# A change to a kernel

A Trainium2 kernel in raw Bass. Each change is traced through the code before it is run; then its result is given, and at the end why.

## The inputs

From the reference program:

~~~python
D_MODEL = 1024
BATCH = 1
SEQ = 512
DEPTH = 2
DIFF_HEADS = 4
DIFF_QK_DIM = 32
DIFF_V_DIM = 64
MLA_HEADS = 6
MLA_Q_RANK = 256
MLA_KV_RANK = 128
MLA_NOPE_DIM = 64
MLA_ROPE_DIM = 32
MLA_V_DIM = 64
DIL_HEADS = 6
DIL_HEAD_DIM = 64
DIL_PAIRS = ((128, 1), (512, 4), (2048, 16))
BAND_BLOCK = 64
Q_BLOCK = 128
ROPE_THETA = 10000.0
A_QK_WIDTH = DIFF_HEADS * 2 * DIFF_QK_DIM
A_WIDTH = DIFF_HEADS * DIFF_V_DIM
B_WIDTH = MLA_HEADS * MLA_V_DIM
C_WIDTH = DIL_HEADS * DIL_HEAD_DIM
MIX_WIDTH = A_WIDTH + B_WIDTH + C_WIDTH
IN_WIDTH = 2 * A_QK_WIDTH + A_WIDTH + MLA_Q_RANK + MLA_KV_RANK + MLA_ROPE_DIM + 3 * C_WIDTH
PEER_HEADS = 8
PEER_N_KEYS = 128
PEER_N_EXPERTS = PEER_N_KEYS * PEER_N_KEYS
PEER_QUERY_DIM = 256
PEER_HALF_DIM = PEER_QUERY_DIM // 2
PEER_TOPK = 16
PEER_CHUNK = 128
DEEPNORM_ALPHA = (2 * DEPTH) ** 0.25
DEEPNORM_BETA = (8 * DEPTH) ** -0.25
LN_EPS = 1e-5
NEG_INF = -1e30
kernel_name = 'hybrid_diff_mla_dilated_peer_encoder'
def setup_inputs(seed: int = 0) -> dict:
    key = jax.random.key(seed)
    ks = jax.random.split(key, 17)
    def nrm(k, shape, scale):
        return jax.random.normal(k, shape, jnp.float32) * scale
    L = DEPTH
    return {
        'x': nrm(ks[0], (BATCH, SEQ, D_MODEL), 1.0),
        'w_in': nrm(ks[1], (L, D_MODEL, IN_WIDTH), D_MODEL ** -0.5),
        'diff_lambda': nrm(ks[2], (L, 4, DIFF_QK_DIM), 0.1),
        'diff_subln_g': 1.0 + nrm(ks[3], (L, DIFF_V_DIM), 0.02),
        'mla_q_norm_g': 1.0 + nrm(ks[4], (L, MLA_Q_RANK), 0.02),
        'mla_kv_norm_g': 1.0 + nrm(ks[5], (L, MLA_KV_RANK), 0.02),
        'mla_w_uq': nrm(ks[6], (L, MLA_Q_RANK, MLA_HEADS * (MLA_NOPE_DIM + MLA_ROPE_DIM)), MLA_Q_RANK ** -0.5),
        'mla_w_ukv': nrm(ks[7], (L, MLA_KV_RANK, MLA_HEADS * (MLA_NOPE_DIM + MLA_V_DIM)), MLA_KV_RANK ** -0.5),
        'w_o': nrm(ks[8], (L, MIX_WIDTH, D_MODEL), MIX_WIDTH ** -0.5 * DEEPNORM_BETA),
        'ln1_g': 1.0 + nrm(ks[9], (L, D_MODEL), 0.02),
        'ln1_b': nrm(ks[10], (L, D_MODEL), 0.02),
        'peer_w_q': nrm(ks[11], (L, D_MODEL, PEER_HEADS * PEER_QUERY_DIM), D_MODEL ** -0.5),
        'peer_sub_keys': nrm(ks[12], (L, PEER_HEADS, 2, PEER_N_KEYS, PEER_HALF_DIM), PEER_HALF_DIM ** -0.5),
        'peer_u': nrm(ks[13], (L, PEER_N_EXPERTS, D_MODEL), D_MODEL ** -0.5),
        'peer_v': nrm(ks[14], (L, PEER_N_EXPERTS, D_MODEL), DEEPNORM_BETA),
        'ln2_g': 1.0 + nrm(ks[15], (L, D_MODEL), 0.02),
        'ln2_b': nrm(ks[16], (L, D_MODEL), 0.02),
    }
def setup_inputs(seed=0):
    import zlib
    import numpy as np
    out = dict(_drawn_inputs(seed))
    spreads = {}
    factors = {'diff_subln_g': 2.941, 'mla_q_norm_g': 5.79, 'mla_kv_norm_g': 5.149}
    for name, (base, spread) in spreads.items():
        noise = np.random.default_rng([zlib.crc32(name.encode()), seed]).standard_normal(out[name].shape)
        drawn = base * np.exp(spread * noise) if base else spread * noise
        out[name] = __import__('jax').numpy.asarray(drawn.astype(out[name].dtype))
    for name, factor in factors.items():
        out[name] = (out[name] * factor).astype(out[name].dtype)
    return out
~~~

## The kernel

This version passes the check below. Parts that the changes do not touch are left out, as marked.

~~~python
import math
from contextlib import ExitStack
import numpy as np
import concourse.bass as bass
from concourse import mybir
F32 = mybir.dt.float32
F32R = mybir.dt.float32r
U32 = mybir.dt.uint32
BF16 = mybir.dt.bfloat16
ALU = mybir.AluOpType
ACT = mybir.ActivationFunctionType
AX_X = mybir.AxisListType.X
ds = bass.ds
P = 128
L = 2
T = 512
D = 1024
TB = T // P
DC = D // P
# ... lines 20 to 23 left out
A_W, C_W = AH * ADV, CH * CDK
# ... lines 25 to 28 left out
COL_C = COL_KR + BROPE
IN_W = COL_C + 3 * C_W
UQ_W = BH * (BNOPE + BROPE)
UKV_W = BH * (BNOPE + BV)
PH, NK, TOPK = 8, 128, 16
NEXP = NK * NK
ALPHA = (2 * L) ** 0.25
LN_EPS = 1e-5
IN_G, IN_N = 8, IN_W // 8
O_G, O_N = 4, D // 4
W_PER = IN_G + O_G
JA, JB, JC = 2 * AH, BH, CH
JOBS = JA + JB + JC
DK = BNOPE + BROPE
VD = 64
MAPS = JOBS * TB
QB = 2 * PH
# ... lines 46 to 60 stand in the diff
NEG = -3.0e38
MASK_W = T + 3 * P
class Steps:
    def __init__(self, eng, sem):
        self.eng, self.sem, self.base, self.n = eng, sem, 0, 0
    def at(self, base):
        self.base, self.n = base, 0
    def done(self, ins):
        ins.then_inc(self.sem, 1)
        self.n += 1
    def wait(self):
        self.eng.wait_ge(self.sem, self.base + self.n)
    def wait_apart(self, waited):
        self.wait()
        self.eng.sem_inc(waited, 1)
def build(nc, a, out):
    ctx = ExitStack()
    base = (nc.sbuf_base + 63) // 64 * 64
    limit = nc.sbuf_usable_end
    class Region:
        def __init__(self, start):
            self.start, self.end = start, start
        def tile(self, name, shape, dt):
            size = int(np.prod(shape[1:])) * (2 if dt == BF16 else 4)
            t = nc.alloc_sbuf_tensor_at(name, list(shape), dt, offset=self.end)
            self.end += (size + 63) // 64 * 64
            assert self.end <= limit, (name, self.end, limit)
            return t
    keep = Region(base)
    x_tok = keep.tile("x_tok", [P, TB, D], F32)
    t_hi = keep.tile("t_hi", [P, DC, T], F32R)
    t_lo = keep.tile("t_lo", [P, DC, T], F32R)
    ident = keep.tile("ident", [P, P], F32)
    iota = keep.tile("iota", [P, P], F32)
# ... lines 95 to 109 left out
    mean_var = keep.tile("mean_var", [P, TB, 2], F32)
    ln_dev = keep.tile("ln_dev", [P, TB], F32)
    ln_inv = keep.tile("ln_inv", [P, TB], F32)
# ... lines 113 to 118 stand in the diff
    ln_rows = nc.alloc_sbuf_tensor_at("ln_rows", [P, 2, D], F32, offset=att.end)
    ln_rows_at = att.end
# ... lines 121 to 154 left out
    o_q = kv_b[:].rearrange("p t d -> p (t d)")[:, 0:TB * A_W].rearrange("p (t h d) -> p t h d", t=TB, h=AH)
    pr = Region(keep.end)
# ... lines 157 to 163 stand in the diff
    scores = pr.tile("scores", [P, UNITS, 2, NK], F32)
    tk = Region(pr.end)
    opt16 = tk.tile("opt16", [P, 2, TOPK, TOPK], BF16)
    wk = tk.tile("wk", [P, 2, NK], F32)
    wk2 = tk.tile("wk2", [P, 2, NK], F32)
    v16 = tk.tile("v16", [P, 2, TOPK], F32)
    x16 = tk.tile("x16", [P, 2, TOPK], U32)
    x16f = tk.tile("x16f", [P, 2, TOPK], F32)
    cand = tk.tile("cand", [P, TOPK, TOPK], F32)
    cand2 = tk.tile("cand2", [P, TOPK * TOPK], F32)
    c16 = tk.tile("c16", [P, TOPK], F32)
    ci = tk.tile("ci", [P, TOPK], U32)
    cab = tk.tile("cab", [P, 2, TOPK], U32)
    cabf = tk.tile("cabf", [P, 2, TOPK], BF16)
    eq = tk.tile("eq", [P, 2, TOPK, TOPK], F32)
    c_all = tk.tile("c_all", [P, UNITS, TOPK], F32)
    i_all = tk.tile("i_all", [P, 2, UNITS * TOPK], F32)
# ... lines 181 to 204 stand in the diff
    consts_set = sem("consts_set")
    s_lay = sem("s_lay")
    s_keys, s_ln = sem("s_keys"), sem("s_ln")
    s_wraw = [sem(f"s_wraw{s}") for s in range(2)]
    s_straw = [sem(f"s_straw{s}") for s in range(2)]
    s_gh = [sem(f"s_gh{s}") for s in range(2)]
    s_hst = [sem(f"s_hst{s}") for s in range(2)]
    s_gst = [sem(f"s_gst{s}") for s in range(2)]
    s_out = sem("s_out")
    tr_ps, tr_hi, tr_lo = sem("tr_ps"), sem("tr_hi"), sem("tr_lo")
# ... lines 215 to 223 left out
    lam_s, lam_e = sem("lam_s"), sem("lam_e")
    ln_var, ln_sd, ln_scaled, ln_norm, ln_done, ln_tail = (sem(n) for n in (
        "ln_var", "ln_sd", "ln_scaled", "ln_norm", "ln_done", "ln_tail"))
    st_h, st_used = sem("st_h"), sem("st_used")
    st_l = [sem(f"st_l{s}") for s in range(2)]
    pq_ready, sc_ps, sc_ev = sem("pq_ready"), sem("sc_ps"), sem("sc_ev")
    warm_done, gelu_done = sem("warm_done"), sem("gelu_done")
# ... lines 231 to 237 stand in the diff
    dve_step, pool_step = sem("dve_step"), sem("pool_step")
    def parts_of(g):
# ... lines 240 to 242 left out
    def _(sp):
        for dst, src in ((x_tok[:], a["x"]), (ident[:], a["ident"]), (iota[:], a["iota"])):
            sp.dma_start(dst, src).then_inc(s_x, 16)
        with sp.Fori(0, L) as l:
            sp.wait_ge(st_used, ST_PER * l + PRIME)
            def w_load(n, s, src):
                sp.wait_ge(wc_lo, W_PER * l + n + 1)
                sp.dma_start(w_raw[:, s, 0:src.shape[1]], src).then_inc(s_wraw[s], 16)
            for s in range(2):
                w_load(s, s, a["w_in"][l, s])
# ... lines 253 to 286 left out
            with sp.Fori(0, EB // 2 - 2) as i:
                for s in range(2):
                    gelu_store(i, s)
                    st_load(i + QB // 2 + 2, s, a["peer_u"][l, 2 * i + 4 + s])
            for s in range(2):
# ... lines 292 to 305 stand in the diff
                sp.sem_inc(waited, 1)
            with sp.Fori(1, EB // 2) as i:
# ... lines 308 to 310 left out
        sp.wait_ge(ln_done, LN_D * 2 * L + LN_D)
        sp.wait_ge(ln_tail, 2 * L + 1)
# ... lines 313 to 315 left out
    def _(pool):
        step = Steps(pool, pool_step)
# ... lines 318 to 322 left out
        per = n_a * JA + 4 + n_b * JB + 2 + n_c * JC + n_mix + 2
        with pool.Fori(0, L) as l:
# ... lines 325 to 434 left out
            def norm_tail(u):
                xs = x_tok[:, TB - 1]
# ... lines 437 to 441 left out
                nc.gpsimd.tensor_tensor(xs, xs, ln_rows[:, 1], ALU.add).then_inc(ln_tail, 1)
            norm_tail(0)
            def rest_block(m, s):
                pool.wait_ge(st_h, ST_PER * l + 2 * m + s + 1)
                nc.gpsimd.tensor_tensor(st_lo[:, s].rearrange("p c f -> p (c f)"), st_raw[:, s],
                                        st_hi[:, s].rearrange("p c f -> p (c f)").bitcast(F32),
# ... lines 448 to 461 stand in the diff
        act.sem_inc(q_ev, PRIME)
        act.sem_inc(pt_act, 1)
        act.sem_inc(s_exp, PRIME)
        act.sem_inc(pj_act, 2 * PRIME)
        act.sem_inc(gelu_done, PRIME)
        act.sem_inc(sc_ev, PRIME)
# ... lines 468 to 473 left out
        with act.Fori(0, L) as l:
# ... lines 475 to 553 left out
            def round_block(m, s):
                act.wait_ge(s_straw[s], (ST_PER // 2 * l + m + 1) * 16)
                act.wait_ge(st_used, ST_PER * l + 2 * m + s + 1)
                nc.scalar.copy(st_hi[:, s].rearrange("p c f -> p (c f)"), st_raw[:, s]).then_inc(st_h, 1)
            round_block(0, 0)
            def deviation(u):
# ... lines 560 to 562 left out
                nc.scalar.activation(x_tok[:, TB - 1], x_tok[:, TB - 1], ACT.Identity, bias=ln_shift[:, TB - 1:TB],
                                     scale=ln_inv[:, TB - 1:TB]).then_inc(ln_norm, 1)
            deviation(0)
            round_chunks(2)
            def keep_query(f, s):
                act.wait_ge(st_used, ST_PER * l + f + 1 + PRIME)
                nc.scalar.copy(pq[:, s], ps[:, s]).then_inc(pq_ready, 1)
            def keep_scores(f, s):
                act.wait_ge(sc_ps, QB * l + f + 1)
                dst = scores[:].rearrange("p (t h) k n -> p t (h k) n", t=TB)[:, :, ds(f, 1), :]
                nc.scalar.copy(dst, ps[:, 2 + s].rearrange("p (t o n) -> p t o n", t=TB, o=1)).then_inc(sc_ev, 1)
            def gelu(m, s):
# ... lines 575 to 581 stand in the diff
                round_block(i + 1, 0)
                keep_query(2 * i + 1, 1)
                keep_scores(2 * i, 0)
                keep_scores(2 * i + 1, 1)
            def load_table(n):
# ... lines 587 to 624 stand in the diff
                with act.Fori(0, BODIES) as q:
                    stage_body(2 * w2 + 1, 1, q, True)
                with act.Fori(0, BODIES) as q:
                    stage_body(2 * w2 + 2, 0, q, True)
# ... lines 629 to 635 stand in the diff
                act.wait_ge(wt_f, EB * l + b + 1 + PRIME)
                act.wait_ge(st_used, ST_PER * l + QB + EB + b + 1)
                nc.scalar.copy(wt_hi[:, s], w_f[:, s]).then_inc(wt_h, 1)
# ... lines 639 to 646 left out
    def _(dve):
        step = Steps(dve, dve_step)
        dve.sem_inc(pj_dve, 2 * PRIME)
        dve.sem_inc(k_ev, PRIME)
        dve.sem_inc(pt_dve, 1)
        dve.sem_inc(s_min, PRIME)
        dve.sem_inc(o_ev, PRIME)
# ... lines 654 to 664 stand in the diff
                for c in range(DC):
                    dve.wait_ge(tr_hi, DC * (3 * l + u) + c + 1)
                    nc.vector.tensor_tensor(t_lo[:, c], ps[:, c], t_hi[:, c].bitcast(F32),
                                            ALU.subtract).then_inc(tr_lo, 1)
            def rest_block(n):
                dve.wait_ge(st_h, ST_PER * l + n + 1)
                nc.vector.tensor_tensor(st_lo[:, 0].rearrange("p c f -> p (c f)"), st_raw[:, 0],
                                        st_hi[:, 0].rearrange("p c f -> p (c f)").bitcast(F32),
                                        ALU.subtract).then_inc(st_l[0], 1)
# ... lines 674 to 808 left out
            def layer_norm(u, at, last):
# ... lines 810 to 821 left out
                for tb in range(LN_D):
                    xs = x_tok[:, tb]
# ... lines 824 to 826 left out
                for tb in range(LN_D):
                    xs = x_tok[:, tb]
                    nc.vector.scalar_tensor_tensor(out=xs, in0=xs, scalar=ln_inv[:, tb:tb + 1], in1=ln_rows[:, 1],
                                                   op0=ALU.mult, op1=ALU.add).then_inc(ln_done, 1)
                assert step.n == n_ln
            layer_norm(0, at, last)
# ... lines 833 to 841 stand in the diff
            dve.sem_inc(waited, 1)
            def top16(sets):
                for values, idx, spare, src in sets:
                    step.done(nc.vector.max(values[:, 0:8], src))
                step.wait_apart(waited)
                for values, idx, spare, src in sets:
                    step.done(nc.vector.max_index(idx[:, 0:8], values[:, 0:8], src))
                    step.done(nc.vector.match_replace(spare, values[:, 0:8], src, NEG))
                step.wait_apart(waited)
                for values, idx, spare, src in sets:
                    step.done(nc.vector.max(values[:, 8:16], spare))
# ... lines 853 to 873 stand in the diff
                step.done(nc.vector.tensor_copy(cabf[:].rearrange("p a b -> p (a b)"),
                                                cab[:].rearrange("p a b -> p (a b)")))
                step.wait()
                ab = "p a b c -> p (a b) c"
                step.done(nc.vector.tensor_tensor(
# ... lines 879 to 892 stand in the diff
            nc.vector.tensor_tensor(c_all[:], c_all[:], c_top[:].unsqueeze(2).to_broadcast([P, UNITS, TOPK]),
                                    ALU.subtract).then_inc(gate_sub, 1)
            dve.wait_ge(gate_exp, l + 1)
            step.done(nc.vector.tensor_reduce(z_all[:, 0], e_all[:], AX_X, ALU.add))
            step.wait()
            step.done(nc.vector.reciprocal(z_all[:, 1], z_all[:, 0]))
# ... lines 899 to 951 stand in the diff
                    for half in range(2):
                        last = row_stats(tb - 1, half)
            layer_norm(1, at, last)
    @block.tensor
    def _(pe):
        pe.sem_inc(pj_ps, PRIME * TB)
        pe.sem_inc(qk_tr, PRIME)
# ... lines 959 to 965 stand in the diff
            nc.tensor.matmul(dst, lhs[0], rhs[0], start=first, stop=False)
            nc.tensor.matmul(dst, lhs[0], rhs[1], start=False, stop=False)
            return nc.tensor.matmul(dst, lhs[1], rhs[0], start=False, stop=last)
        with pe.Fori(0, L) as l:
            def turn(src, norms=None):
                for tb in range(TB):
# ... lines 972 to 975 left out
                    for c in range(DC):
                        last = nc.tensor.transpose(ps[:, c, tb * P:(tb + 1) * P], src[:, tb, c * P:(c + 1) * P],
# ... lines 978 to 1108 left out
            for k in range(O_G):
                if k >= 2:
                    pe.wait_ge(pj_res, TB * (O_G * l + k - 1))
# ... lines 1112 to 1123 stand in the diff
                pe.wait_ge(pq_ready, QB * l + f + 1)
                pe.wait_ge(sc_ev, QB * l + f + 1)
                for tb in range(TB):
                    rows = slice(tb * P, (tb + 1) * P)
                    last = nc.tensor.matmul(ps[:, 2 + s, tb * NK:(tb + 1) * NK], pq[:, s, rows],
                                            keys[:, ds(f, 1)].rearrange("p o n -> p (o n)"), start=True, stop=True)
# ... lines 1130 to 1136 stand in the diff
            with pe.Fori(1, QB // 2) as i:
# ... lines 1138 to 1172 stand in the diff
                pe.wait_ge(st_l[s], ST_PER // 2 * l + (QB + EB) // 2 + i + 1 + 1)
# ... lines 1174 to 1187 stand in the diff
                for s in range(2):
                    gather(i, s)
# ... lines 1190 to 1192 left out
def rope_table(width):
    half = width // 2
# ... lines 1195 to 1204 left out
def kernel(**inputs):
# ... lines 1206 to 1214 left out
    arrays = {
        "x": x["x"].reshape(TB, P, D).transpose(1, 0, 2),
        "ident": np.eye(P, dtype=np.float32),
        "iota": np.tile(np.arange(P, dtype=np.float32), (P, 1)),
# ... lines 1219 to 1225 left out
        "ln1": np.stack([x["ln1_g"], x["ln1_b"]], 1), "ln2": np.stack([x["ln2_g"], x["ln2_b"]], 1),
        "peer_w_q": columns(x["peer_w_q"], QB),
# ... lines 1228 to 1233 stand in the diff
    aps = {k[3:]: nc.dram_tensor(k, v.shape, mybir.dt.from_np(v.dtype), kind="ExternalInput").ap()
           for k, v in arrays.items()}
# ... lines 1236 to 1239 left out
~~~

## The check

Each version is built for the chip and then run in the instruction-level simulator with its race detector on. The run must end, and the outputs must be finite and agree with the reference within bounds. A version can fail by a data race, a semaphore race, a deadlock, NaN or inf, wrong values, a read of memory that it has not written, or a refusal by the build. The simulator fills memory that was never written with NaN and refuses most reads of bytes that still belong to an earlier tile.

## Change 1, to the kernel above

~~~diff
--- before.py
+++ after.py
@@ -46,15 +46,26 @@
 EB = NEXP // P
 ST_PER = QB + 2 * EB
 UNITS = TB * PH
-WIN, WIN_T = 8, T // 8
+SLOTS = PH * TOPK
+DB = TB - 1
+TN = T - P
+URING, VRING = 8, 4
+SPARSE_U0 = PH
+SPARSE_UN = SLOTS // URING
+ZONE_R, ZONE_B0, ZONE_BN = 4, 16, 18
+WIN, WIN_T = 6, TN // 6
 GRP = 4
 RING = 4
-BODY_T = 16
+OH_T = 16
+OH_G = OH_T // GRP
+BODY_T = 32
 GROUPS = BODY_T // GRP
 BODIES = WIN_T // BODY_T
+STORES = 2 * BODIES
 WIN_D = WIN // 2 - 1
 T_D = 2 * WIN_D * WIN_T
-assert IN_G * IN_N == IN_W and 2 * UNITS + 2 * WIN * BODIES == EB
+PRE = EB // 2 - WIN * BODIES
+assert IN_G * IN_N == IN_W and SPARSE_U0 + SPARSE_UN <= UNITS and EB == SLOTS
 PRIME = 2
 LN_D = TB - 1
 BIG = 1.0e30
@@ -113,6 +124,7 @@
     ln_shift = keep.tile("ln_shift", [P, TB], F32)
     eps = keep.tile("eps", [P, 1], F32)
     warm = keep.tile("warm", [P, 1], F32)
+    e_base = keep.tile("e_base", [P, 1], F32)
     att = Region(keep.end)
     h = att.tile("h", [P, TB, IN_W], F32)
     w_raw = att.tile("w_raw", [P, 2, DC * IN_N], F32)
@@ -157,7 +169,7 @@
     st_raw = pr.tile("st_raw", [P, 2, DC * P], F32)
     st_hi = pr.tile("st_hi", [P, 2, DC, P], F32R)
     st_lo = pr.tile("st_lo", [P, 2, DC, P], F32R)
-    h_out = pr.tile("h_out", [P, 2, T], F32)
+    h_out = pr.tile("h_out", [P, 2, TN], F32)
     shared = pr.end
     keys = pr.tile("keys", [P, QB, NK], F32)
     pq = pr.tile("pq", [P, 2, T], F32)
@@ -181,24 +193,36 @@
     e_all = tk.tile("e_all", [P, UNITS, TOPK], F32)
     c_top = tk.tile("c_top", [P, UNITS], F32)
     z_all = tk.tile("z_all", [P, 2, UNITS], F32)
+    sp_r = Region(tk.end)
+    idx_f = sp_r.tile("idx_f", [P, SLOTS], F32)
+    idx = sp_r.tile("idx", [P, SLOTS], U32)
+    idx_u = sp_r.tile("idx_u", [P, 2, URING], U32)
+    idx_v = sp_r.tile("idx_v", [P, 2, VRING], U32)
+    dot_8 = sp_r.tile("dot_8", [P, URING], F32)
+    dots = sp_r.tile("dots", [P, SLOTS], F32)
+    w_sp = sp_r.tile("w_sp", [P, SLOTS], F32)
     gb = Region(shared)
-    i_t = gb.tile("i_t", [P, 2, T], F32)
-    g_t = gb.tile("g_t", [P, T], F32)
-    oh_2 = gb.tile("oh_2", [P, BODY_T, P], F32)
-    oh_1 = gb.tile("oh_1", [P, BODY_T, P], F32)
-    iota_ps_bank, eq_bank = 6, 7
+    i_t = gb.tile("i_t", [P, 2, TN], F32)
+    g_t = gb.tile("g_t", [P, TN], F32)
+    oh_2 = gb.tile("oh_2", [P, OH_T, P], F32)
+    oh_1 = gb.tile("oh_1", [P, OH_T, P], F32)
+    iota_ps_bank = 6
+    vr = Region(shared)
+    v_row = vr.tile("v_row", [P, VRING, D], F32)
     vp = Region(ln_rows_at + 2 * D * 4)
     g_in = vp.tile("g_in", [P, 2, T_D], F32)
-    h_in = vp.tile("h_in", [P, 2, T], F32)
-    w_f = vp.tile("w_f", [P, 2, T], F32)
-    wt_hi = vp.tile("wt_hi", [P, 2, T], F32R)
-    wt_lo = vp.tile("wt_lo", [P, 2, T], F32R)
+    h_in = vp.tile("h_in", [P, 2, TN], F32)
+    w_f = vp.tile("w_f", [P, 2, TN], F32)
+    wt_hi = vp.tile("wt_hi", [P, 2, TN], F32R)
+    wt_lo = vp.tile("wt_lo", [P, 2, TN], F32R)
     ga = Region((limit - 2 * NK * WIN_T * 4) // 64 * 64)
     g_stage = ga.tile("g_stage", [P, 2, NK, WIN_T], F32)
-    assert vp.end <= ga.start and gb.end <= ln_rows_at + 2 * D * 4
+    u_at = (limit - URING * D * 4) // 64 * 64
+    u_row = nc.alloc_sbuf_tensor_at("u_row", [P, URING, D], F32, offset=u_at)
+    assert max(vp.end, sp_r.end) <= ga.start and vp.end <= tk.end and max(gb.end, vr.end) <= ln_rows_at and tk.end <= u_at
     ps = ctx.enter_context(nc.psum_tensor("ps", [P, 8, 512], F32))
     gates_d = nc.dram_tensor("gates_d", [EB, P, T_D], F32, kind="Internal").ap()
-    gelu_d = nc.dram_tensor("gelu_d", [EB, P, T], F32, kind="Internal").ap()
+    gelu_d = nc.dram_tensor("gelu_d", [EB, P, TN], F32, kind="Internal").ap()
     def sem(name):
         return ctx.enter_context(nc.semaphore(name))
     s_x = sem("s_x")
@@ -231,7 +255,11 @@
     gate_sub, gate_exp, gate_ready, sel_tr, sel_act = (sem(n) for n in (
         "gate_sub", "gate_exp", "gate_ready", "sel_tr", "sel_act"))
     oh_ready, g_tok, g_ev = sem("oh_ready"), sem("g_tok"), sem("g_ev")
-    eq_ready = sem("eq_ready")
+    idx_u_set, idx_v_set = sem("idx_u_set"), sem("idx_v_set")
+    idx_ready, u_dot, dots_kept, h_sp = sem("idx_ready"), sem("u_dot"), sem("dots_kept"), sem("h_sp")
+    w_ready, v_acc = sem("w_ready"), sem("v_acc")
+    s_urow = [sem(f"s_urow{r}") for r in range(URING)]
+    s_vrow = [sem(f"s_vrow{r}") for r in range(VRING)]
     wt_f, wt_h, wt_l = sem("wt_f"), sem("wt_h"), sem("wt_l")
     v_rows, ffn_done = sem("v_rows"), sem("ffn_done")
     waited = sem("waited")
@@ -292,14 +320,14 @@
                 gelu_store(EB // 2 - 2, s)
                 st_load((QB + EB) // 2, s, a["peer_v"][l, s])
             for s in range(2):
-                sp.wait_ge(s_gst[s], 16 * (BODIES * WIN_D * (l + 1) + 1))
+                sp.wait_ge(s_gst[s], 16 * (STORES * WIN_D * (l + 1) + 1))
                 sp.wait_ge(s_hst[s], 16 * (EB // 2 * l + 1 + 1))
                 sp.sem_inc(waited, 1)
             for s in range(2):
                 gated_load(0, s)
             for s in range(2):
                 gelu_store(EB // 2 - 1, s)
-            sp.wait_ge(g_tok, T // GRP * (l + 1) + GROUPS)
+            sp.wait_ge(g_tok, TN // GRP * (l + 1) + OH_G)
             sp.dma_start(ln_rows[:], a["ln2"][l].partition_broadcast(P)).then_inc(s_ln, 16)
             for s in range(2):
                 sp.wait_ge(s_hst[s], 16 * (EB // 2 * (l + 1) + 1))
@@ -448,14 +476,76 @@
                                         ALU.subtract).then_inc(st_l[s], 1)
             with pool.Fori(0, QB // 2 + 1) as m:
                 rest_block(m, 1)
-            with pool.Fori(QB // 2 + 1, QB // 2 + UNITS + 2) as m:
+            with pool.Fori(QB // 2 + 1, QB // 2 + ZONE_B0 // 2) as m:
                 for s in range(2):
                     rest_block(m, s)
-            with pool.Fori(QB // 2 + UNITS + 2, (QB + EB) // 2 + 1) as m:
+            def gather_rows(dst, number, table, landed):
+                nc.gpsimd.indirect_dma_start(
+                    out=dst, out_offset=None, in_=table,
+                    in_offset=bass.IndirectOffsetOnAxis(ap=number, axis=0)).then_inc(landed, 16)
+            def round_u(j, half, first=False):
+                nc.gpsimd.tensor_copy(idx_u[:, half], idx[:, ds(URING * j, URING)]).then_inc(idx_u_set, 1)
+                pool.wait_ge(idx_u_set, SPARSE_UN * l + j + 1)
+                pool.sem_inc(waited, 1)
+                for k in range(URING):
+                    if not first:
+                        pool.wait_ge(u_dot, SLOTS * l + URING * (j - 1) + k + 1)
+                        pool.sem_inc(waited, 1)
+                    gather_rows(u_row[:, k], idx_u[:, half, k:k + 1], a["peer_ur"], s_urow[k])
+                    yield k
+            def zone(z, rounds, done):
+                for r in rounds:
+                    for k in round_u(ZONE_R * z + r, r % 2):
+                        while done * ZONE_R * URING < (URING * r + k + 1) * ZONE_BN - ZONE_BN // 2:
+                            rest_block(z * (ZONE_BN // 2) + QB // 2 + (ZONE_B0 + done) // 2, done % 2)
+                            done += 1
+                assert done == ZONE_BN
+            pool.wait_ge(idx_ready, l + 1)
+            pool.sem_inc(waited, 1)
+            for k in round_u(0, 0, first=True):
+                pass
+            done = 0
+            while done * ZONE_R < ZONE_BN:
+                rest_block(QB // 2 + (ZONE_B0 + done) // 2, done % 2)
+                done += 1
+            zone(0, range(1, ZONE_R), done)
+            with pool.Fori(1, SPARSE_UN // ZONE_R) as z:
+                zone(z, range(ZONE_R), 0)
+            with pool.Fori(QB // 2 + (ZONE_B0 + SPARSE_UN // ZONE_R * ZONE_BN) // 2, (QB + EB) // 2 + 1) as m:
                 for s in range(2):
                     rest_block(m, s)
-            with pool.Fori((QB + EB) // 2 + 1, ST_PER // 2) as m:
-                rest_block(m, 1)
+            v_rows_all = a["peer_v"].rearrange("l b p d -> (l b p) d")
+            def numbers_v(g, half):
+                nc.gpsimd.tensor_copy(idx_v[:, half], idx[:, ds(VRING * g, VRING)]).then_inc(idx_v_set, 1)
+                pool.wait_ge(idx_v_set, SLOTS // VRING * l + g + 1)
+                pool.sem_inc(waited, 1)
+            def gather_v(g, half, k, first=False):
+                if not first:
+                    pool.wait_ge(v_acc, SLOTS * l + VRING * (g - 1) + k + 1)
+                    pool.sem_inc(waited, 1)
+                gather_rows(v_row[:, k], idx_v[:, half, k:k + 1], v_rows_all, s_vrow[k])
+            def rest_value(i, o):
+                if o % 4 != 0:
+                    rest_block(4 * i + (QB + EB) // 2 + (o + 2) // 2, o % 2)
+            pool.wait_ge(g_tok, TN // GRP * (l + 1) + OH_G)
+            pool.sem_inc(waited, 1)
+            numbers_v(0, 0)
+            for k in range(VRING):
+                gather_v(0, 0, k, first=True)
+            with pool.Fori(0, EB // 8 - 1) as i:
+                for part in range(2):
+                    g = 2 * i + 1 + part
+                    numbers_v(g, 1 - part)
+                    for k in range(VRING):
+                        rest_value(i, 4 * part + k)
+                        gather_v(g, 1 - part, k)
+            last_i = EB // 8 - 1
+            numbers_v(2 * last_i + 1, 1)
+            for k in range(VRING):
+                rest_value(last_i, k)
+                gather_v(2 * last_i + 1, 1, k)
+            rest_value(last_i, VRING)
+            rest_value(last_i, VRING + 1)
             norm_tail(1)
     @block.scalar
     def _(act):
@@ -575,7 +665,7 @@
                 b = 2 * m + s
                 act.wait_ge(st_used, ST_PER * l + QB + b + 1 + PRIME)
                 act.wait_ge(s_hst[s], (EB // 2 * l + m + 1) * 16)
-                nc.scalar.activation(h_out[:, s], ps[:, s], ACT.Gelu).then_inc(gelu_done, 1)
+                nc.scalar.activation(h_out[:, s], ps[:, s, 0:TN], ACT.Gelu).then_inc(gelu_done, 1)
             with act.Fori(0, QB // 2) as i:
                 round_block(i, 1)
                 keep_query(2 * i, 0)
@@ -587,38 +677,42 @@
                 act.wait_ge(warm_done, EB // 2 * l + n + 1)
                 nc.scalar.activation(warm[:], eps[:], ACT.Gelu).then_inc(warm_done, 1)
             round_block(QB // 2, 1)
-            with act.Fori(0, UNITS) as i:
+            with act.Fori(0, PRE) as i:
                 load_table(i)
                 for s in range(2):
                     gelu(i, s)
                     round_block(i + QB // 2 + 1, s)
+            act.wait_ge(dots_kept, SPARSE_UN * (l + 1))
+            nc.scalar.activation(dots[:], dots[:], ACT.Gelu).then_inc(h_sp, 1)
             act.wait_ge(gate_sub, l + 1)
             nc.scalar.activation(e_all[:], c_all[:], ACT.Exp).then_inc(gate_exp, 1)
-            load_table(UNITS)
-            gelu(UNITS, 0)
-            round_block(UNITS + QB // 2 + 1, 0)
+            load_table(PRE)
+            gelu(PRE, 0)
+            round_block(PRE + QB // 2 + 1, 0)
             for k in range(3):
                 act.wait_ge(sel_tr, 3 * l + k + 1)
-                nc.scalar.copy(g_t[:] if k == 2 else i_t[:, k], ps[:, 5 + k]).then_inc(sel_act, 1)
-            gelu(UNITS, 1)
-            round_block(UNITS + QB // 2 + 1, 1)
+                nc.scalar.copy(g_t[:] if k == 2 else i_t[:, k], ps[:, 5 + k, 0:TN]).then_inc(sel_act, 1)
+            gelu(PRE, 1)
+            round_block(PRE + QB // 2 + 1, 1)
             def keep_gates(sw, q, body, g):
-                act.wait_ge(g_tok, T // GRP * l + GROUPS * body + g + 1 + GROUPS)
+                act.wait_ge(g_tok, TN // GRP * l + GROUPS * body + g + 1 + OH_G)
                 nc.scalar.copy(g_stage[:, sw, :, ds(q * BODY_T + GRP * g, GRP)], parts_of(g)).then_inc(g_ev, 1)
             def stage_body(w, sw, q, store):
                 body = w * BODIES + q
-                load_table(body + UNITS + 1)
+                load_table(body + PRE + 1)
                 if store:
-                    n_q = NK // BODIES
-                    act.wait_ge(g_ev, T // GRP * l + WIN_T // GRP * w + RING)
-                    act.dma_start(gates_d[ds(q * n_q, n_q), :, ds(w * WIN_T - WIN_T, WIN_T)].rearrange("n p t -> p n t"),
-                                  g_stage[:, 1 - sw, ds(q * n_q, n_q)]).then_inc(s_gst[1 - sw], 16)
-                act.wait_ge(s_gst[sw], (BODIES * (WIN_D * l + (w - sw) // 2) + 1) * 16)
+                    n_q = NK // STORES
+                    act.wait_ge(g_ev, TN // GRP * l + WIN_T // GRP * w + RING)
+                    for part in range(2):
+                        n0 = q * 2 * n_q + part * n_q
+                        act.dma_start(gates_d[ds(n0, n_q), :, ds(w * WIN_T - WIN_T, WIN_T)].rearrange("n p t -> p n t"),
+                                      g_stage[:, 1 - sw, ds(n0, n_q)]).then_inc(s_gst[1 - sw], 16)
+                act.wait_ge(s_gst[sw], (STORES * (WIN_D * l + (w - sw) // 2) + 1) * 16)
                 for s in range(2):
                     for g in range(s * GROUPS // 2, (s + 1) * GROUPS // 2):
                         keep_gates(sw, q, body, g)
-                    gelu(body + UNITS + 1, s)
-                    round_block(body + UNITS + QB // 2 + 2, s)
+                    gelu(body + PRE + 1, s)
+                    round_block(body + PRE + QB // 2 + 2, s)
             with act.Fori(0, BODIES) as q:
                 stage_body(0, 0, q, False)
             with act.Fori(0, WIN_D) as w2:
@@ -629,7 +723,7 @@
             with act.Fori(0, BODIES - 1) as q:
                 stage_body(WIN - 1, 1, q, False)
             for g in range(GROUPS):
-                act.wait_ge(g_tok, T // GRP * (l + 1) - GROUPS + g + 1 + GROUPS)
+                act.wait_ge(g_tok, TN // GRP * (l + 1) - GROUPS + g + 1 + OH_G)
                 nc.scalar.copy(g_stage[:, 1, :, (BODIES - 1) * BODY_T + GRP * g:(BODIES - 1) * BODY_T + GRP * (g + 1)],
                                parts_of(g)).then_inc(g_ev, 1)
             def round_gated(b, s):
@@ -654,11 +748,11 @@
         dve.sem_inc(st_l[0], 1)
         dve.sem_inc(wt_f, PRIME)
         dve.sem_inc(ln_done, LN_D)
-        dve.sem_inc(oh_ready, 1)
         nc.vector.memset(eps[:], LN_EPS).then_inc(consts_set, 1)
         nc.vector.memset(zeros[:], 0.0).then_inc(consts_set, 1)
-        n_pre, n_sub, n_ln, n_unit, n_gate = 4, 1, 2 + LN_D, 25, 4
-        per = n_pre + JOBS + n_sub + 2 * n_ln + 1 + UNITS * n_unit + n_gate
+        nc.vector.memset(e_base[:], 0.0)
+        n_pre, n_sub, n_ln, n_unit, n_top, n_idx, n_gate = 4, 1, 2 + LN_D, 25, 4, 2, 5
+        per = n_pre + JOBS + n_sub + 2 * n_ln + n_top + UNITS * n_unit + n_idx + n_gate
         with dve.Fori(0, L) as l:
             at = per * l
             def rest_chunks(u):
@@ -833,9 +927,15 @@
             at = at + n_ln
             rest_chunks(2)
             step.at(at)
-            step.done(nc.vector.tensor_copy(opt16[:].rearrange("p a b c -> p (a b) c"),
-                                            iota[:, 0:TOPK].unsqueeze(1).to_broadcast([P, 2 * TOPK, TOPK])))
-            at = at + 1
+            x_ps = ps[:, 4:6].rearrange("p b n -> p (b n)")
+            dve.wait_ge(tr_lo, DC * (3 * l + 3))
+            step.done(nc.vector.tensor_copy(x_ps, x_tok[:, 0]))
+            step.done(nc.vector.tensor_copy(opt16[:, 1], iota[:, 0:TOPK].unsqueeze(1).to_broadcast([P, TOPK, TOPK])))
+            step.done(nc.vector.tensor_scalar(idx_f[:, 0:TOPK], iota[:, 0:TOPK], float(TOPK), None, ALU.mult))
+            step.wait()
+            step.done(nc.vector.tensor_copy(opt16[:, 0], idx_f[:, 0:TOPK].unsqueeze(1).to_broadcast([P, TOPK, TOPK])))
+            assert step.n == n_top
+            at = at + n_top
             with dve.Fori(0, QB // 2) as i:
                 rest_block(2 * i + 2)
             dve.wait_ge(sc_ev, QB * (l + 1) + PRIME)
@@ -853,21 +953,50 @@
                 step.wait_apart(waited)
                 for values, idx, spare, src in sets:
                     step.done(nc.vector.max_index(idx[:, 8:16], values[:, 8:16], spare))
-            with dve.Fori(0, UNITS) as i:
-                step.at(at + n_unit * i)
+            def unit(i, between=None):
+                def fill(k):
+                    if between is not None:
+                        between(k)
                 step.done(nc.vector.tensor_copy(wk[:].rearrange("p a b -> p (a b)"),
                                                 scores[:, ds(i, 1)].rearrange("p u a b -> p (u a b)")))
+                fill(0)
                 step.wait_apart(waited)
-                top16([(v16[:, k], x16[:, k], wk2[:, k], wk[:, k]) for k in range(2)])
+                sets = [(v16[:, k], x16[:, k], wk2[:, k], wk[:, k]) for k in range(2)]
+                for k, (values, found, spare, src) in enumerate(sets):
+                    step.done(nc.vector.max(values[:, 0:8], src))
+                fill(1)
+                step.wait_apart(waited)
+                for values, found, spare, src in sets:
+                    step.done(nc.vector.max_index(found[:, 0:8], values[:, 0:8], src))
+                    step.done(nc.vector.match_replace(spare, values[:, 0:8], src, NEG))
+                step.wait_apart(waited)
+                for values, found, spare, src in sets:
+                    step.done(nc.vector.max(values[:, 8:16], spare))
+                fill(2)
+                step.wait_apart(waited)
+                for values, found, spare, src in sets:
+                    step.done(nc.vector.max_index(found[:, 8:16], values[:, 8:16], spare))
                 step.wait()
                 step.done(nc.vector.tensor_copy(x16f[:].rearrange("p a b -> p (a b)"),
                                                 x16[:].rearrange("p a b -> p (a b)")))
                 step.done(nc.vector.tensor_tensor(cand[:], v16[:, 0].unsqueeze(2).to_broadcast([P, TOPK, TOPK]),
                                                   v16[:, 1].unsqueeze(1).to_broadcast([P, TOPK, TOPK]), ALU.add))
+                fill(3)
                 step.wait_apart(waited)
-                top16([(c16, ci, cand2[:], cand[:].rearrange("p a b -> p (a b)"))])
+                sums = cand[:].rearrange("p a b -> p (a b)")
+                step.done(nc.vector.max(c16[:, 0:8], sums))
+                fill(4)
+                step.wait_apart(waited)
+                step.done(nc.vector.max_index(ci[:, 0:8], c16[:, 0:8], sums))
+                step.done(nc.vector.match_replace(cand2[:], c16[:, 0:8], sums, NEG))
+                step.wait_apart(waited)
+                step.done(nc.vector.max(c16[:, 8:16], cand2[:]))
+                fill(5)
+                step.wait_apart(waited)
+                step.done(nc.vector.max_index(ci[:, 8:16], c16[:, 8:16], cand2[:]))
+                fill(6)
                 step.wait()
-                step.done(nc.vector.tensor_scalar(cab[:, 0], ci[:], 4, None, ALU.logical_shift_right))
+                step.done(nc.vector.tensor_scalar(cab[:, 0], ci[:], TOPK * (TOPK - 1), None, ALU.bitwise_and))
                 step.done(nc.vector.tensor_scalar(cab[:, 1], ci[:], TOPK - 1, None, ALU.bitwise_and))
                 step.done(nc.vector.tensor_copy(c_all[:, ds(i, 1)], c16[:].unsqueeze(1)))
                 step.wait()
@@ -879,14 +1008,46 @@
                     eq[:].rearrange(ab), opt16[:].rearrange(ab),
                     cabf[:].rearrange("p a b -> p (a b)").unsqueeze(2).to_broadcast([P, 2 * TOPK, TOPK]),
                     ALU.is_equal))
+                fill(7)
                 step.wait()
                 step.done(nc.vector.tensor_tensor(
                     eq[:], eq[:], x16f[:].unsqueeze(2).to_broadcast([P, 2, TOPK, TOPK]), ALU.mult))
                 step.wait()
                 step.done(nc.vector.tensor_reduce(i_all[:, :, ds(i * TOPK, TOPK)], eq[:], AX_X, ALU.add))
                 step.wait()
+            with dve.Fori(0, SPARSE_U0) as i:
+                step.at(at + n_unit * i)
+                unit(i)
                 assert step.n == n_unit
-            at = at + n_unit * UNITS
+            at = at + n_unit * SPARSE_U0
+            step.at(at)
+            step.done(nc.vector.scalar_tensor_tensor(out=idx_f[:], in0=i_all[:, 0, 0:SLOTS], scalar=float(NK),
+                                                     in1=i_all[:, 1, 0:SLOTS], op0=ALU.mult, op1=ALU.add))
+            step.wait()
+            nc.vector.tensor_scalar(idx[:], idx_f[:], e_base[:, 0:1], None, ALU.add).then_inc(idx_ready, 1)
+            dve.wait_ge(idx_ready, l + 1)
+            step.done(nc.vector.tensor_scalar(e_base[:], e_base[:], float(NEXP), None, ALU.add))
+            assert step.n == n_idx
+            at = at + n_idx
+            with dve.Fori(0, SPARSE_UN) as j:
+                def row_dot(k):
+                    dve.wait_ge(s_urow[k], 16 * (SPARSE_UN * l + j + 1))
+                    nc.vector.tensor_tensor_reduce(out=u_row[:, k], in0=x_ps, in1=u_row[:, k], scale=1.0, scalar=0.0,
+                                                   op0=ALU.mult, op1=ALU.add,
+                                                   accum_out=dot_8[:, k:k + 1]).then_inc(u_dot, 1)
+                step.at(at + n_unit * j)
+                unit(j + SPARSE_U0, row_dot)
+                dve.wait_ge(u_dot, SLOTS * l + URING * (j + 1))
+                nc.vector.tensor_copy(dots[:, ds(URING * j, URING)], dot_8[:]).then_inc(dots_kept, 1)
+                dve.wait_ge(dots_kept, SPARSE_UN * l + j + 1)
+                dve.sem_inc(waited, 1)
+                assert step.n == n_unit
+            at = at + n_unit * SPARSE_UN
+            with dve.Fori(0, UNITS - SPARSE_U0 - SPARSE_UN) as j:
+                step.at(at + n_unit * j)
+                unit(j + SPARSE_U0 + SPARSE_UN)
+                assert step.n == n_unit
+            at = at + n_unit * (UNITS - SPARSE_U0 - SPARSE_UN)
             step.at(at)
             step.done(nc.vector.tensor_copy(c_top[:].unsqueeze(2), c_all[:, :, 0:1]))
             step.wait()
@@ -899,53 +1060,74 @@
             step.wait()
             nc.vector.tensor_tensor(e_all[:], e_all[:], z_all[:, 1].unsqueeze(2).to_broadcast([P, UNITS, TOPK]),
                                     ALU.mult).then_inc(gate_ready, 1)
+            dve.wait_ge(gate_ready, l + 1)
+            dve.wait_ge(h_sp, l + 1)
+            dve.sem_inc(waited, 1)
+            step.done(nc.vector.tensor_tensor(w_sp[:], dots[:], e_all[:, 0:PH].rearrange("p u k -> p (u k)"), ALU.mult))
             dve.wait_ge(sel_act, 3 * (l + 1))
             iota_ps = ps[:, iota_ps_bank, 0:P]
             step.done(nc.vector.tensor_copy(iota_ps, iota[:]))
             step.wait_apart(waited)
             assert step.n == n_gate
             at = at + n_gate
-            eq_ps = ps[:, eq_bank].rearrange("p (t n) -> p t n", t=GRP)
             steps_n = iota_ps.unsqueeze(1).to_broadcast([P, GRP, P])
             with dve.Fori(0, WIN * BODIES) as body:
                 for g in range(GROUPS):
-                    def chosen(k):
-                        return i_t[:, k, ds(body * BODY_T + GRP * g, GRP)].unsqueeze(2).to_broadcast([P, GRP, P])
-                    dve.wait_ge(oh_ready, T // GRP * l + GROUPS * body + g + 1)
+                    r = g % OH_G
+                    t0 = body * BODY_T + GRP * g
+                    dve.wait_ge(g_tok, TN // GRP * l + GROUPS * body + g + 1)
                     dve.sem_inc(waited, 1)
-                    nc.vector.tensor_tensor(eq_ps, steps_n, chosen(0), ALU.is_equal).then_inc(eq_ready, 1)
-                    dve.wait_ge(g_tok, T // GRP * l + GROUPS * body + g + 1)
-                    dve.sem_inc(waited, 1)
-                    nc.vector.tensor_tensor(oh_2[:, GRP * g:GRP * (g + 1)], steps_n, chosen(1), ALU.is_equal)
-                    dve.wait_ge(eq_ready, T // GRP * l + GROUPS * body + g + 1)
-                    gates = g_t[:, ds(body * BODY_T + GRP * g, GRP)]
-                    nc.vector.tensor_tensor(oh_1[:, GRP * g:GRP * (g + 1)], eq_ps,
-                                            gates.unsqueeze(2).to_broadcast([P, GRP, P]), ALU.mult).then_inc(oh_ready, 1)
+                    nc.vector.tensor_tensor(oh_2[:, GRP * r:GRP * (r + 1)], steps_n,
+                                            i_t[:, 1, ds(t0, GRP)].unsqueeze(2).to_broadcast([P, GRP, P]), ALU.is_equal)
+                    for k in range(GRP):
+                        last = nc.vector.tensor_scalar(oh_1[:, GRP * r + k], iota_ps, i_t[:, 0, ds(t0 + k, 1)],
+                                                       g_t[:, ds(t0 + k, 1)], ALU.is_equal, ALU.mult)
+                    last.then_inc(oh_ready, 1)
+            acc = ps[:, 6:8].rearrange("p b n -> p (b n)")
+            dve.wait_ge(oh_ready, TN // GRP * (l + 1))
+            dve.sem_inc(waited, 1)
+            nc.vector.memset(acc, 0.0).then_inc(w_ready, 1)
+            dve.wait_ge(w_ready, l + 1)
+            dve.sem_inc(waited, 1)
             def gated(b, s):
                 i = (b - s) // 2
                 dve.wait_ge(s_gh[s], (EB // 2 * l + i + 1) * 32)
-                dve.wait_ge(g_ev, T // GRP * (l + 1) + RING)
+                dve.wait_ge(g_ev, TN // GRP * (l + 1) + RING)
                 nc.vector.tensor_tensor(w_f[:, s, 0:T_D], g_in[:, s], h_in[:, s, 0:T_D], ALU.mult)
                 nc.vector.tensor_tensor(
-                    w_f[:, s, T_D:T].rearrange("p (w o t) -> p w o t", w=2, o=1), g_stage[:, :, ds(b, 1), :],
-                    h_in[:, s, T_D:T].rearrange("p (w o t) -> p w o t", w=2, o=1), ALU.mult).then_inc(wt_f, 1)
+                    w_f[:, s, T_D:TN].rearrange("p (w o t) -> p w o t", w=2, o=1), g_stage[:, :, ds(b, 1), :],
+                    h_in[:, s, T_D:TN].rearrange("p (w o t) -> p w o t", w=2, o=1), ALU.mult).then_inc(wt_f, 1)
                 dve.wait_ge(wt_h, EB * l + b + 1)
                 nc.vector.tensor_tensor(wt_lo[:, s], w_f[:, s], wt_hi[:, s].bitcast(F32), ALU.subtract).then_inc(wt_l, 1)
+            def add_row(b, r):
+                dve.wait_ge(s_vrow[r], 16 * (SLOTS // VRING * l + (b - r) // VRING + 1))
+                dve.wait_ge(v_acc, SLOTS * l + b)
+                dve.sem_inc(waited, 1)
+                nc.vector.scalar_tensor_tensor(out=acc, in0=v_row[:, r], scalar=w_sp[:, ds(b, 1)], in1=acc,
+                                               op0=ALU.mult, op1=ALU.add).then_inc(v_acc, 1)
+            def four(b, size):
+                for k in range(size):
+                    gated(b + k + 1, (k + 1) % 2)
+                    if k == 0:
+                        rest_block(QB + EB + b + 2)
+                    add_row(b + k, k)
             gated(0, 0)
-            with dve.Fori(0, EB // 2 - 1) as i:
-                gated(2 * i + 1, 1)
-                rest_block(2 * i + QB + EB + 2)
-                gated(2 * i + 2, 0)
-            gated(EB - 1, 1)
+            with dve.Fori(0, EB // 4 - 1) as i:
+                four(4 * i, 4)
+            four(EB - 4, 3)
+            add_row(EB - 1, VRING - 1)
             for tb in range(TB + 1):
                 if tb < TB:
-                    if tb < TB - 1:
-                        dve.wait_ge(v_rows, (TB - 1) * l + tb + 1)
+                    if tb == 0:
+                        dve.wait_ge(v_acc, SLOTS * (l + 1))
+                    elif tb < TB - 1:
+                        dve.wait_ge(v_rows, (DB - 1) * l + tb)
                     else:
                         dve.wait_ge(st_used, ST_PER * (l + 1) + PRIME)
                     xs = x_tok[:, tb]
+                    total = acc if tb == 0 else ps[:, 2 * tb - 2:2 * tb].rearrange("p b n -> p (b n)")
                     nc.vector.scalar_tensor_tensor(
-                        out=xs, in0=xs, scalar=ALPHA, in1=ps[:, 2 * tb:2 * tb + 2].rearrange("p b n -> p (b n)"),
+                        out=xs, in0=xs, scalar=ALPHA, in1=total,
                         op0=ALU.mult, op1=ALU.add).then_inc(ffn_done, 1)
                 if tb > 0:
                     dve.wait_ge(ffn_done, TB * l + tb)
@@ -959,7 +1141,7 @@
         pe.sem_inc(pt_ps, PRIME)
         pe.sem_inc(pv_done, PRIME)
         pe.sem_inc(st_used, PRIME)
-        pe.sem_inc(g_tok, GROUPS)
+        pe.sem_inc(g_tok, OH_G)
         pe.wait_ge(s_x, 3 * 16)
         pe.wait_ge(consts_set, 2)
         def product(dst, lhs, rhs, first, last):
@@ -1112,12 +1294,12 @@
                 group(IN_G + k, k % 2, O_N, 1 if k == 0 else None)
             turn(x_tok, 2 * l + 1)
             pe.wait_ge(s_keys, 16 * (l + 1))
-            def stationary(m, s, dst, operand=None):
+            def stationary(m, s, dst, rows, operand=None):
                 pe.wait_ge(st_l[s], ST_PER // 2 * l + m + 1 + 1)
                 for c in range(DC):
                     if operand is not None:
                         split_chunk(operand, c)
-                    last = product(dst, (st_hi[:, s, c], st_lo[:, s, c]), (t_hi[:, c], t_lo[:, c]), c == 0,
+                    last = product(dst, (st_hi[:, s, c], st_lo[:, s, c]), (t_hi[:, c, rows], t_lo[:, c, rows]), c == 0,
                                    c == DC - 1)
                 last.then_inc(st_used, 1)
             def key_scores(f, s):
@@ -1130,7 +1312,7 @@
                 last.then_inc(sc_ps, 1)
             def query_pair(i, operand=None):
                 for s in range(2):
-                    stationary(i, s, ps[:, s], operand if s == 0 else None)
+                    stationary(i, s, ps[:, s], slice(0, T), operand if s == 0 else None)
                 for s in range(2):
                     key_scores(2 * i + s, s)
             query_pair(0, 2)
@@ -1138,35 +1320,35 @@
                 query_pair(i)
             def experts(m, s):
                 pe.wait_ge(gelu_done, EB * l + 2 * m + s + 1)
-                stationary(m + QB // 2, s, ps[:, s])
-            with pe.Fori(0, UNITS) as i:
+                stationary(m + QB // 2, s, ps[:, s, 0:TN], slice(P, T))
+            with pe.Fori(0, PRE) as i:
                 for s in range(2):
                     experts(i, s)
-            experts(UNITS, 0)
+            experts(PRE, 0)
             pe.wait_ge(gate_ready, l + 1)
             for k in range(3):
                 src = e_all[:].rearrange("p u k -> p (u k)") if k == 2 else i_all[:, k]
-                for tb in range(TB):
-                    last = nc.tensor.transpose(ps[:, 5 + k, tb * P:(tb + 1) * P], src[:, tb * P:(tb + 1) * P], ident[:])
+                for d in range(DB):
+                    last = nc.tensor.transpose(ps[:, 5 + k, d * P:(d + 1) * P], src[:, (d + 1) * P:(d + 2) * P], ident[:])
                 last.then_inc(sel_tr, 1)
-            experts(UNITS, 1)
+            experts(PRE, 1)
             def spread(body, g):
-                pe.wait_ge(g_ev, T // GRP * l + GROUPS * body + g + 1)
-                pe.wait_ge(oh_ready, T // GRP * l + GROUPS * body + g + 1 + 1)
+                pe.wait_ge(g_ev, TN // GRP * l + GROUPS * body + g + 1)
+                pe.wait_ge(oh_ready, TN // GRP * l + GROUPS * body + g + 1)
                 for k in range(GRP):
-                    last = nc.tensor.matmul(ps[:, 2 + g % RING, k * P:(k + 1) * P], oh_2[:, GRP * g + k],
-                                            oh_1[:, GRP * g + k], start=True, stop=True)
+                    last = nc.tensor.matmul(ps[:, 2 + g % RING, k * P:(k + 1) * P], oh_2[:, GRP * (g % OH_G) + k],
+                                            oh_1[:, GRP * (g % OH_G) + k], start=True, stop=True)
                 last.then_inc(g_tok, 1)
             with pe.Fori(0, WIN * BODIES - 1) as body:
                 for g in range(GROUPS):
                     spread(body, g)
                     if g % (GROUPS // 2) == 1:
-                        experts(body + UNITS + 1, g // (GROUPS // 2))
+                        experts(body + PRE + 1, g // (GROUPS // 2))
             for g in range(GROUPS):
                 spread(WIN * BODIES - 1, g)
             pe.wait_ge(gelu_done, EB * (l + 1) + PRIME)
-            pe.wait_ge(g_ev, T // GRP * (l + 1) + RING)
-            for bank in range(8):
+            pe.wait_ge(g_ev, TN // GRP * (l + 1) + RING)
+            for bank in range(2 * DB):
                 nc.tensor.matmul(ps[:, bank], zeros_bf[:, 0:P], zeros_bf[:, 0:T], start=True, stop=True,
                                  skip_group_check=True)
             def gather(i, s, final=False):
@@ -1174,14 +1356,14 @@
                 pe.wait_ge(wt_l, EB * l + 2 * i + s + 1)
                 v_hi = st_hi[:, s].rearrange("p c f -> p (c f)")
                 v_lo = st_lo[:, s].rearrange("p c f -> p (c f)")
-                for tb in range(TB):
-                    rows = slice(tb * P, (tb + 1) * P)
+                for d in range(DB):
+                    rows = slice(d * P, (d + 1) * P)
                     for w, v in ((wt_hi, v_hi), (wt_hi, v_lo), (wt_lo, v_hi)):
                         for half in range(2):
-                            last = nc.tensor.matmul(ps[:, 2 * tb + half], w[:, s, rows],
+                            last = nc.tensor.matmul(ps[:, 2 * d + half], w[:, s, rows],
                                                     v[:, half * 512:(half + 1) * 512], start=False, stop=True,
                                                     skip_group_check=True)
-                    if final and tb < TB - 1:
+                    if final and d < DB - 1:
                         last.then_inc(v_rows, 1)
                 last.then_inc(st_used, 1)
             with pe.Fori(0, EB // 2 - 1) as i:
@@ -1228,6 +1410,7 @@
         "peer_keys": x["peer_sub_keys"].transpose(0, 4, 1, 2, 3).reshape(L, P, QB, NK),
         "peer_u": x["peer_u"].reshape(L, EB, P, DC, P).transpose(0, 1, 4, 3, 2).reshape(L, EB, P, DC * P),
         "peer_v": x["peer_v"].reshape(L, EB, P, D),
+        "peer_ur": x["peer_u"].reshape(L * NEXP, D),
     }
     nc = bacc.Bacc("TRN2", target_bir_lowering=False, num_devices=1)
     arrays = {f"in_{k}": np.ascontiguousarray(v) for k, v in arrays.items()}
~~~

### Trace

1. Hunks in order.
 - Constants: SLOTS=128, TN=384, WIN=6, WIN_T=64, BODY_T=32, GROUPS=8, BODIES=2, STORES=4, T_D=256, PRE=52.
 - SBUF: new `e_base`, `sp_r` tiles, `u_row` at the top, `v_row` at `shared`; `h_out`, `i_t`, `g_t`, `h_in`, `w_f`, `wt_*` shrink to TN.
 - Semaphores: `eq_ready` goes; `idx_*`, `u_dot`, `dots_kept`, `h_sp`, `w_ready`, `v_acc`, `s_urow`, `s_vrow` come.
 - SP: new counts for `s_gst` and `g_tok`.
 - Pool: row gathers interleaved with `rest_block`.
 - ACT: Gelu of `dots`, PRE counts, split stores.
 - DVE: `x_ps` (banks 4-5), `unit` with `row_dot`, `idx`, one-hots, `acc` (banks 6-7), `add_row`.
 - PE: rows P:T, three token blocks, banks 0-5.
 - Host: `peer_ur`.

2. Step counts. `n_top`: `x_ps`, `opt16[:, 1]`, `idx_f`, `opt16[:, 0]` make 4. `unit`: 1+10+2+5+3+1+1+1+1=25. `n_idx`: `idx_f` and `e_base`, 2. `n_gate` gains `w_sp`, 5. `cab[:, 0]` is now masked with 240 and compared with 16*iota; 240 is exact in bf16. These agree.

3. Does `x_ps` collide with PE or ACT? The write follows `dve.wait_ge(tr_lo, DC * (3 * l + 3))`, so the turn into banks 4-5 has been evacuated. Queries use banks 0-1 and key scores 2-3. The next writers of banks 4-5, the `sel_tr` transposes and `spread`, wait on `gate_ready` and `oh_ready`, both after every `row_dot`. Only one input of `row_dot` is in PSUM, which the Trainium skill's PSUM page allows. Closed.

4. The u gathers. Round j, k waits `u_dot` for URING*(j-1)+k+1, so `row_dot` j-1, k is complete before `u_row[:, k]` is overwritten. `idx_u` half j%2 is rewritten only after round j-1 waited for all dots of round j-2. First zone: 5 rests after round 0; the last test at r=3, k=7 is done*32 < 567, giving 18. Four zones cover m=16 to 51; the Pool loops around them cover 9-15 and 52-72. ACT rounds up to m=60 before it waits on `dots_kept`, so no cycle there. `u_row` is the second half of `g_stage`; that is written only after `g_tok`, behind all dots.

5. One-hots and gates. `g_tok` is primed 4; group n waits n+1, meaning group n-4 was consumed: correct for four `oh` slots. `oh_ready` loses its prime and PE's wait loses its extra 1. `s_gst`: at w=2, l=0 the wait is (4*1+1)*16 after four stores of window 0; per layer each slot gets 8, which SP waits for. Experts: 52+1+11=64. `load_table` also 64. Closed.

6. Value rests. DVE takes blocks 146, 150, ..., 270. Pool takes o=1,2,3,5,6,7: 147,148,149,151,152,153 for i=0; the tail gives 267,268,269,271. Can the mixed increments of `st_l[0]` swap? Pool's 148 needs `st_h` of 148, which needs PE to have used 146, after DVE's increment. Ordered. Deadlock: gated(5) needs block 147, which Pool does after a gather waiting for add 0, already issued; gated(9) needs 151, after a gather waiting for add 4, issued in the trip before. No cycle found.

7. `acc`: the memset waits for all `oh_ready`, so the reads of `iota_ps` in bank 6 are over, and PE's zeroing and gathers stop at bank 5. Row k weights use `w_sp[:, b]`, units 0-7 being token block 0. `idx` plus `e_base` gives l*16384+e, matching both flattened tables. `e_base` is set by a memset without an increment, but later DVE instructions on that strict FIFO are waited for before its read. Closed.

8. Who else owns the bytes of `v_row`? `pr = Region(keep.end)` holds `st_raw`, `st_hi`, `st_lo` (8192 each) and `h_out` (2*384*4=3072): `shared` is keep.end+27648. `v_row` is 4*4096=16384, spanning 27648 to 44032; slot 2 is 35840-39936 and slot 3 is 39936-44032. `att = Region(keep.end)` holds `h`, 4*2336*4=37376 bytes, then `w_raw`, 2*8*292*4=18688: 37376 to 56064, its slot 0 ending at 46720. So `w_raw[:, 0]` overlaps the rear of `v_row[:, 2]` and all of `v_row[:, 3]`.

9. What orders the next layer's load of `w_raw` after the last use of `v_row`? At l=1 SP runs `sp.wait_ge(st_used, ST_PER * l + PRIME)`, then `w_load(0, 0, ...)` behind `sp.wait_ge(wc_lo, W_PER * l + n + 1)`. The `st_used` wait is met by PE's last gather, b=127, which needs `wt_l` 128, raised in `gated(127, 1)`. DVE's order at the end is, in `four(EB - 4, 3)` with k=2: `gated(127, 1)`, then `add_row(126, 2)`; then `add_row(EB - 1, VRING - 1)`. Both adds come after the increment that lets PE finish, and they read `v_row` slots 2 and 3. PE does not wait on `v_acc`.

10. Can another wait close it? Waits on `v_acc` are only in Pool and DVE; the name is new, so unchanged unprinted lines cannot hold one. `wc_lo` 13 for l=1, n=0 is one beyond the 12 weight groups of layer 0, so with its prime it must be met by layer 0's weights, long before `v_row`; layer 1's own groups cannot supply it, since they need this load. SP's gated loads concern `h_in` and `g_in`. Pool's last `rest_value` for block 271 follows the issue of the slot 3 gather, not its landing: the Trainium skill's DMA page says only the full completion semaphore shows that data has landed and that two DMAs are not ordered by the engines. So the slot 3 gather's write and `add_row(127)`'s read both stand unordered against SP's DMA into `w_raw[:, 0]`.

11. In the old kernel the bytes under `w_raw[:, 0]` held one-hots, whose last reader was PE, earlier on the same queue than its last `st_used` increment; that wait sufficed then. The new DVE and DMA users are not covered.

12. Forecast: counts, banks and queues otherwise hold up. The fault met first is the unordered write of layer 1's `w_in` block over `v_row` slots 2 and 3, at the turn from layer 0 to layer 1. No semaphore separates them on any schedule, so the race detector should report a data race; wrong values would only be its consequence.

Verdict before the run: it fails with a data race (chance of passing: 8 in 100).

### Result

The version failed with a data race.

~~~text
RaceCondition: Single-core race (core 0)
WRITE(w_raw_76) without proper synchronization with prior op READ(v_row_144) which is DVE instruction #2497, but this WRITE is only synchronized with DVE instructions through #2496. The current op is SDMA packets on HWDGE queue of SP (qSPDynamicHW) engines 0,1,2,3,4,5,6,7,8,9,10,11,12,13,14,15 (#684 on engine 0).
Prior Instruction I-6122 : DVE TensorScalarPtr out=[dt.float32@ps_set+3072:[[4096, 128], [1, 1024]]] in=[dt.float32@v_row_144_set+2048:[[4096, 128], [1, 1024]], dt.float32@w_sp_139_set+126:[[128, 128], [1, 1]], dt.float32@ps_set+3072:[[4096, 128], [1, 1024]]] op0=AluOpType.mult reverse0=False op1=AluOpType.add reverse1=False apply_transpose=False is_tensor_scalar_addr=False is_scalar_tensor_tensor=True is_tensor_tensor_scan=False negate_second_output=False  update:S[v_acc]++1
Current Instruction I-177 :  SP DMACopy out=[dt.float32@w_raw_76_set:[[4672, 128], [1, 2336]], R64[SP_bcreg0_lo:SP_bcreg0_hi]] in=[dt.float32@in_w_in_set:R[SP_tmp_175][[2336, 128], [1, 2336]], R64[SP_bcreg0_lo:SP_bcreg0_hi]] queue=qSPDynamicHW mode=Copy oob_is_err=True cce_op=AluOpType.bypass single_packet=False ant_dge_precooked=True  update:S[s_wraw0]+=16
~~~

## Trying a fix

Step 9 found this fault. DVE #2497, `update:S[v_acc]++1`, reads `v_row` slot 2 (+2048) with `w_sp` column 126: `add_row(126, 2)`. SP's load I-177 into `w_raw` is ordered only through #2496. SP must wait for all `v_acc` increments of the earlier layers, which also covers slot 3.

~~~diff
--- before.py
+++ after.py
@@ -274,4 +274,6 @@
         with sp.Fori(0, L) as l:
             sp.wait_ge(st_used, ST_PER * l + PRIME)
+            sp.wait_ge(v_acc, SLOTS * l)
+            sp.sem_inc(waited, 1)
             def w_load(n, s, src):
                 sp.wait_ge(wc_lo, W_PER * l + n + 1)
~~~

At l=1 SP now waits for 128 adds; each add follows its gather's full count, so reads and landings in `v_row` both precede the load. At l=0 the count is 0. Layer 1 increments `v_acc` only after this wait, and no add of layer 0 needs a later SP load, so neither a semaphore race nor a deadlock arises. The remaining risk is a second fault that this race hid, in left-out lines or layer 1 reuse. Chance of passing: 83 in 100.

The patched version passed the check.

The run confirms that the wait on `v_acc` orders both last adds, and through them the slot 3 gather, before the load; it was not run on a chip. The patch cures the fault. It gives up the overlap of layer 1's first `w_in` loads with those adds, also for `w_raw[:, 1]`, which starts at 46720, past `v_row`. No run tested whether the line `sp.sem_inc(waited, 1)` is needed.

## Why change 1 failed

The rule, from the message and the Trainium skill's architecture page, is that engines are ordered only by semaphores: a wait that PE's progress satisfies orders SP behind PE and behind what PE itself waited for, not behind what DVE issues afterwards.

Before the change that was enough for `w_raw[:, 0]`, since PE was the last reader of the bytes under it.

A chip lacks the order too: an add delayed past the load would read weights. How often that would happen is not run.

The trace in hindsight. The forecast of the trace was right. Steps 8 and 9 decided it and hold.

The slot 3 pairs of step 10, the add and the gather's write, are not in the message; the new wait orders both. Step 10's reading of `wc_lo` ("with its prime it must be met") rests on left-out lines; the message bears it out in that no later DVE sync was found. The closings in steps 3 to 7 agree with the pass of the patched version, which leaves those places unchanged.

To carry over. When a change lays a new buffer over bytes that the next loop trip reloads, check that the reload's wait follows the last reads and writes of the new buffer, not just those of the buffer that stood there before.
